# A change to a kernel

A Trainium2 kernel in raw Bass. Each change is traced through the code before it is run; then its result is given, and at the end why.

## The inputs

From the reference program:

~~~python
D_MODEL = 1024
BATCH = 1
SEQ = 512
DEPTH = 2
N_MIXERS = 2
N_A_LAYERS = (DEPTH + 1) // 2
N_B_LAYERS = DEPTH // 2
DIL_CONFIGS = ((128, 1), (512, 4), (2048, 16))
N_GROUPS = len(DIL_CONFIGS)
A_HEADS = 8
A_HEAD_DIM = 128
A_WIDTH = A_HEADS * A_HEAD_DIM
A_QKV_COLS = 3 * N_GROUPS * A_WIDTH
B_HEADS = 8
Q_LORA = 256
KV_LORA = 128
NOPE_DIM = 128
ROPE_DIM = 64
V_DIM = 128
QK_DIM = NOPE_DIM + ROPE_DIM
B_IN_COLS = Q_LORA + KV_LORA + ROPE_DIM
D_FF = 4 * D_MODEL
ROPE_THETA = 10000.0
EPS = 1e-6
Q_BLOCK = 128
NEG_FILL = -1e30
DEPTH_2 = 1
D_MIX = D_MODEL
D_ATTN = D_MIX // 2
D_LRU = D_MIX - D_ATTN
HEAD_DIM = 64
V_DIM_2 = 2 * HEAD_DIM
N_ATTN_HEADS = D_ATTN // V_DIM_2
N_LRU_BLOCKS = 8
LRU_BLOCK = D_LRU // N_LRU_BLOCKS
CONV_WIDTH = 4
CONV_PAD = (CONV_WIDTH // 2, CONV_WIDTH - 1 - CONV_WIDTH // 2)
LRU_C = 8.0
MIX_IN = 3 * D_ATTN + 2 * D_LRU
D_FF_2 = ((8 * D_MODEL // 3 + 127) // 128) * 128
N_SUB = 3
_first_inputs = second_inputs
def setup_inputs(seed=0):
    out = dict(first_inputs(seed))
    for name, value in second_inputs(seed + 1).items():
        if name != "x":
            out[name + "_2"] = value
    return out
def setup_inputs(seed=0):
    import zlib
    import numpy as np
    out = dict(_drawn_inputs(seed))
    spreads = {}
    factors = {'norm_mix': 3.663,
     'a_q_gain': 8.0,
     'a_k_gain': 8.0,
     'b_q_a_gain': 8.0,
     'b_kv_a_gain': 4.324,
     'b_q_gain': 8.0,
     'b_k_gain': 8.0,
     'b_ada_2': 4.08,
     'norm_g_2': 4.033,
     'lru_lambda_2': 25.167,
     'conv_w_2': 5.209,
     'conv_b_2': 8.0,
     'lru_w_gate_2': 5.924,
     'lru_b_gate_2': 8.0}
    for name, (base, spread) in spreads.items():
        noise = np.random.default_rng([zlib.crc32(name.encode()), seed]).standard_normal(out[name].shape)
        drawn = base * np.exp(spread * noise) if base else spread * noise
        out[name] = __import__('jax').numpy.asarray(drawn.astype(out[name].dtype))
    for name, factor in factors.items():
        out[name] = (out[name] * factor).astype(out[name].dtype)
    return out
~~~

## The kernel

This version passes the check below. Parts that the changes do not touch are left out, as marked.

~~~python
from contextlib import ExitStack
import numpy as np
import concourse.bass as bass
from concourse import mybir
F32 = mybir.dt.float32
F32R = mybir.dt.float32r
I32 = mybir.dt.int32
ALU = mybir.AluOpType
ACT = mybir.ActivationFunctionType
AX = mybir.AxisListType
P = 128
T = 512
RES = 4
D = 1024
KT = D // P
UNIT = KT * P
# ... lines 17 to 22 left out
FFN_CHUNKS = 4
HID = 22
HALF = HID // 2
# ... lines 26 to 28 left out
ROW = 4 * T
A_UNITS = HEADS * 9
U_A = 0
U_AO = U_A + A_UNITS
U_F0 = U_AO + KT
U_BIN = U_F0 + FFN_CHUNKS * 16
U_BQ = U_BIN + 4
U_BK = U_BQ + 3
U_BV = U_BK + 1
U_BO = U_BV + 1
U_F1 = U_BO + KT
U_S1 = U_F1 + FFN_CHUNKS * 16
U_MI = U_S1 + 2 * 3 * HALF
# ... lines 42 to 48 stand in the diff
def slot(u):
    if u < R2:
        return u % 3
    if u < R3:
        return (u - R2) % 4
    return ((R3 - R2) % 4 + (u - R3) % 3) % 4
def slot_use(u):
    return sum(slot(v) == slot(u) for v in range(u))
COLS = {}
def _cols():
    n = 0
    for name, width in (("norm_mix", 16), ("norm_ffn", 16), ("a_q_gain", 3), ("a_k_gain", 3),
                        ("b_q_a_gain", 2), ("b_kv_a_gain", 1), ("b_q_gain", 2), ("b_k_gain", 2),
# ... lines 62 to 68 left out
def build(nc, stream, x_in, cols_in, crow_in, lam_in, pos_in, ada_in, gate_in, rope_in, consts_in, mask_in, out, stop="all"):
    with ExitStack() as ctx:
# ... lines 71 to 88 left out
        raw = fixed("raw", [P, 4, UNIT])
        w_hi = fixed("w_hi", [P, 4, UNIT], F32R)
        w_lo = fixed("w_lo", [P, 4, UNIT], F32R)
# ... lines 92 to 143 left out
        s_hi = at("s_hi", [P, HALF, T], arena + 16 * KB, F32R)
        s_lo = at("s_lo", [P, HALF, T], arena + 38 * KB, F32R)
# ... lines 146 to 172 left out
        S = {}
        names = ("gz mm lo hi raw0 raw1 raw2 raw3 x_in0 x_in1 par_in tab_in msk_in pre_a pre_v pre_p btab gw_in cpos_in out_st "
# ... lines 175 to 185 left out
        CREDIT = {"mm": 3, "lo": 3, "A_mx": 2, "A_T": 2, "A_PV": 1, "A_pt": 2, "A_oL": 1,
                  "AD": 3, "ADc": 1, "F_x": 4, "F_s": 2, "F_lo": 2, "B_oL": 1}
        def after(name, idx):
            v = idx + 1 + CREDIT.get(name, 0)
            return S[name], (max(v, 0) if isinstance(v, int) else v)
# ... lines 191 to 196 left out
        def f32(t):
            return t.bitcast(F32)
        def tile_of(t, sl, w):
            return t[:, sl, w * P:(w + 1) * P]
        block = ctx.enter_context(nc.Block())
        def b_out(e):
            def ends_unit(f):
                return (f < 12 and f % 4 == 3) or f in (19, 27)
            if ends_unit(e):
                return after("mm", U_BQ + e // 4 if e < 12 else U_BK if e == 19 else U_BV)
            return after("B_out", sum(not ends_unit(f) for f in range(e)))
        def sum_event(nn, last=True):
            return sum(8 if n in (0, 5, 6) else 2 for n in range(nn + last)) - last
# ... lines 210 to 221 left out
        def sw_out(ph, half, o):
            if o == KT - 1:
                return after("mm", (U_S1, U_S2)[ph] + 33 * half + 32)
            return after("Sw_out", (2 * ph + half) * (KT - 1) + o)
        @block.sync
        def _(sp):
            def load_unit(u, sl, use0):
                sp.wait_ge(*after("lo", u - 3))
                sp.dma_start(raw[:, sl, :], stream[bass.ds(u, 1)].rearrange("a p n -> (a p) n")) \
                  .then_inc(S[f"raw{sl}"], 16)
            def load_ada(c, sl):
                sp.wait_ge(*after("AD", c - 3))
                sp.dma_start(ada_raw[:, sl, :], ada_in[bass.ds(c, 1)].rearrange("a p n -> (a p) n")) \
                  .then_inc(S[f"ada{sl}"], 16)
# ... lines 236 to 240 left out
            for u in range(3):
                load_unit(u, slot(u), 0)
# ... lines 243 to 247 left out
            with sp.Fori(1, A_UNITS // 3) as i:
                for j in range(3):
                    load_unit(i * 3 + j, j, 0)
            for u in range(U_AO, U_F0):
                load_unit(u, slot(u), 0)
            def ffn_loads(layer):
                sp.wait_ge(*after(("A_oL", "B_oL")[layer], HEADS - 1))
                sp.dma_start(crow[:], crow_in).then_inc(S["crow_in"], 16)
                with sp.Fori(0, FFN_CHUNKS) as i:
                    for j in range(16):
                        load_unit((U_F0, U_F1)[layer] + i * 16 + j, slot((U_F0, U_F1)[layer] + j), 0)
# ... lines 259 to 261 left out
            for u in range(U_BIN, U_F1):
                load_unit(u, slot(u), 0)
                if u == U_BIN + 3:
                    sp.wait_ge(*after("F_x", 31))
                    sp.dma_start(b_cos[:], rope_in[2]).then_inc(S["btab"], 16)
                    sp.dma_start(b_sin[:], rope_in[3]).then_inc(S["btab"], 16)
            ffn_loads(1)
            loop = (UNITS - U_S1) // 3
            with sp.Fori(0, loop) as i:
                for j in range(3):
                    load_unit(U_S1 + i * 3 + j, slot(U_S1 + j), 0)
            for u in range(U_S1 + 3 * loop, UNITS):
                load_unit(u, slot(u), 0)
            for k in range(KT):
                sp.wait_ge(*y_added(2, k))
                sp.dma_start(out[:, k, :], x[:, k, :]).then_inc(S["out_st"], 16)
            sp.wait_ge(S["out_st"], 16 * KT)
# ... lines 279 to 297 stand in the diff
                    half = slice(64 * par, 64 * par + 64)
                    pool.wait_ge(*after("P_sq", 4 * i + 2 * par))
# ... lines 300 to 320 stand in the diff
                    pool.wait_ge(*after("M_ge", t - 2))
                nc.gpsimd.tensor_tensor(z, m_gl[:, t, :], m_gl[:, t, :], ALU.mult).then_inc(S["M_gl"], 1)
                pool.wait_ge(*after("M_gl", 3 * t))
# ... lines 324 to 331 stand in the diff
                pool.wait_ge(*after("M_hs", 2 * t))
                pool.wait_ge(*after("M_ge", t))
                nc.gpsimd.tensor_tensor(m_gl[:, t, :].rearrange("p (r i) -> p r i", r=RES),
                                        m_gl[:, t, :].rearrange("p (r i) -> p r i", r=RES),
                                        m_h[:, t, :].rearrange("p (i r) -> p r i", r=RES), ALU.mult).then_inc(S["M_hs"], 1)
                pool.wait_ge(*after("M_hs", 2 * t + 1))
                nc.gpsimd.tensor_scalar(m_gl[:, t, :], m_gl[:, t, :], 0.5, None, ALU.mult).then_inc(S["M_rec"], 1)
            for t in range(4):
# ... lines 340 to 348 stand in the diff
            credits(pe, "mm", "A_T", "A_PV")
            def mm3(o, whi, wlo, xh, xl, start, stop):
                nc.tensor.matmul(o, whi, xh, start=start, stop=False)
                nc.tensor.matmul(o, whi, xl, start=False, stop=False)
                return nc.tensor.matmul(o, wlo, xh, start=False, stop=stop)
            def unit(u, sl, o, xh, xl, ready=None):
                pe.wait_ge(*after("lo", u))
                for k in range(KT):
                    if ready:
                        pe.wait_ge(*ready(k))
                    last = mm3(o, tile_of(w_hi, sl, k), tile_of(w_lo, sl, k), xh[:, k, :], xl[:, k, :], k == 0, k == KT - 1)
                last.then_inc(S["mm"], 1)
            def unit_pair(u, slots, outs, xh, xl, ready):
                pe.wait_ge(*after("lo", u + 1))
                for k in range(KT):
                    pe.wait_ge(*ready(k))
                    for sl, o in zip(slots, outs):
                        last = mm3(o, tile_of(w_hi, sl, k), tile_of(w_lo, sl, k), xh[:, k, :], xl[:, k, :], k == 0, k == KT - 1)
                        if k == KT - 1:
                            last.then_inc(S["mm"], 1)
# ... lines 369 to 381 left out
            def transposes(src, o, n):
                for b in range(n):
                    last = nc.tensor.transpose(o[:, b * P:(b + 1) * P], src[:, b * P:(b + 1) * P], ident[:])
                return last
            def a_post(h, j, par):
# ... lines 387 to 392 left out
                if j < 6:
                    pe.wait_ge(*after("A_sl", 6 * h + j))
                    c = slice((j % 2) * T, (j % 2 + 1) * T)
                    nc.tensor.matmul(bank(7), ones_r[:], w_hi[:, 3, c], start=True, stop=False)
                    nc.tensor.matmul(bank(7), ones_r[:], w_lo[:, 3, c], start=False, stop=True).then_inc(S["A_ms"], 1)
# ... lines 398 to 417 left out
            def a_values(g, r):
# ... lines 419 to 423 left out
                for b in (1, 2):
                    last = nc.tensor.matmul(bank(6, P, r * P), a_v[:, b, r * P:(r + 1) * P], a_pt[:, r, (b + 1) * P:(b + 2) * P],
                                            start=(r == 0 and b == 1), stop=(r == 3 and b == 2), skip_group_check=True)
                if r == 3:
                    out = bank(6).rearrange("p (r i) -> p r i", r=RES)
                    for t in range(4):
                        for c in range(2):
                            u = (t + c) % 4
                            last = nc.tensor.matmul(out[:, :, 32 * t:32 * t + 32], a_v[:, 0, u * P:(u + 1) * P],
                                                    a_pt[:, :, c * P + 32 * t:c * P + 32 * t + 32],
                                                    start=False, stop=(c == 1), skip_group_check=True)
                last.then_inc(S["A_PV"], 1)
            def a_head(h, par, project=True, attend=True):
                for j in range(9):
                    n = 9 * h + j
                    if project:
                        first = not attend
                        if first and j == 0:
                            unit_pair(U_A, (0, 1), (bank(0), bank(1)), h_hi, h_lo, norm_ready(0))
                        elif not first or j >= 2:
# ... lines 444 to 456 left out
            def outward(u0, xh, xl, ready, free, kind, nn):
                pe.wait_ge(*free(1))
                unit_pair(u0, (slot(u0), slot(u0 + 1)), (bank(0), bank(1)), xh, xl, ready)
                for o in range(2, KT):
                    pe.wait_ge(*free(o))
                    unit(u0 + o, slot(u0 + o), bank(o % 4), xh, xl)
                if kind == "Y":
                    collected_sums(kind, nn)
            def ffn(layer, i, first=False, last=False):
                u0 = (U_F0, U_F1)[layer]
                c = 4 * layer + i
                for j in range(16):
                    if first and j in (0, 2):
# ... lines 470 to 476 left out
                    sl = slot(u0 + j)
                    if j == 1:
                        unit_pair(u0 + 16 * i, (slot(u0), sl), (bank(0), bank(1)), *FFN_IN[layer], norm_ready(1 + 2 * layer))
                        if first:
                            collected_sums("N", 1 + 2 * layer)
                    elif 2 <= j < 8:
                        unit(u0 + 16 * i + j, sl, bank(j % 4), *FFN_IN[layer])
                    elif j >= 8:
                        unit(u0 + 16 * i + j, sl, bank(j % 4), f_hi, f_lo,
                             (lambda k: after("F_lo", 8 * c + k)) if j == 8 else None)
                if last and layer == 1:
                    collected_sums("N", 4)
            def swiglu(ph, half):
                u0 = (U_S1, U_S2)[ph] + 33 * half
                c = 2 * ph + half
                for n in range(30):
# ... lines 493 to 495 left out
                    elif e >= 0:
                        pe.wait_ge(*after("Sw_s", HALF * c + e // 2))
# ... lines 498 to 500 left out
                    if n < 2:
                        if n == 1:
                            unit_pair(u0, (slot(u0), slot(u0 + 1)), (bank(0), bank(1)), h_hi, h_lo, norm_ready((4, 6)[ph]))
                        continue
                    if n < 22:
                        unit(u0 + n, slot(u0 + n), o, h_hi, h_lo)
                        continue
                    d = n - 22
                    for k in range(HALF):
                        w = HALF * d + k
                        u = u0 + 22 + w // KT
                        if w % KT == 0:
                            pe.wait_ge(*after("lo", u))
                        if d == 0:
                            pe.wait_ge(*after("Sw_lo", HALF * c + k))
                        m = mm3(o, tile_of(w_hi, slot(u), w % KT), tile_of(w_lo, slot(u), w % KT),
                                s_hi[:, k, :], s_lo[:, k, :], k == 0, k == HALF - 1)
# ... lines 518 to 532 left out
            with pe.Fori(0, 3) as i:
# ... lines 534 to 537 left out
            outward(U_AO, a_oh, a_ol, lambda k: after("A_oL", k), lambda o: after("R_x", o - 4), "N", 1)
            ffn(0, 0, first=True)
            with pe.Fori(1, FFN_CHUNKS - 1) as i:
                ffn(0, i)
            ffn(0, FFN_CHUNKS - 1, last=True)
# ... lines 543 to 548 left out
            unit_pair(U_BIN, (slot(U_BIN), slot(U_BIN + 1)), (bank(0), bank(1)), h_hi, h_lo, norm_ready(2))
            collected_sums("N", 2)
            b_sum(0)
            for o in range(2, 4):
                pe.wait_ge(*after("F_x", 28 + o))
                unit(U_BIN + o, slot(U_BIN + o), bank(o), h_hi, h_lo)
# ... lines 555 to 559 left out
            for e in range(28):
                if e < 12:
                    tiles = [(U_BQ + (2 * e + k) // KT, (2 * e + k) % KT, k) for k in range(2)]
                elif e < 20:
                    tiles = [(U_BK, e - 12, 2)]
                u = tiles[0][0] if e < 20 else U_BV
# ... lines 566 to 569 left out
                pe.wait_ge(*after("lo", u))
# ... lines 571 to 575 left out
                if e < 20:
                    for n, (u, w, k) in enumerate(tiles):
                        m = mm3(o, tile_of(w_hi, slot(u), w), tile_of(w_lo, slot(u), w), b_lh[:, k, :], b_ll[:, k, :],
                                n == 0, n == len(tiles) - 1)
                else:
                    half, tok = divmod(e - 20, 4)
                    c = slice(tok * P, (tok + 1) * P)
                    whi, wlo = (w[:, slot(U_BV), half * 512:(half + 1) * 512] for w in (w_hi, w_lo))
# ... lines 584 to 596 left out
            def b_step(h, par, r, scores=True, turn=True, values=True):
# ... lines 598 to 611 left out
                if values:
# ... lines 613 to 618 left out
                    for b in range(RES):
                        last = nc.tensor.matmul(bank(4 + vp, P, rr * P), b_hv[:, vp, b * P:(b + 1) * P],
                                                b_pt[:, (r - 3) % 2, b * P:(b + 1) * P], start=(b == 0), stop=(b == 3))
                    last.then_inc(S["B_PV"], 1)
            def b_head(h, par, first=False, prepare=True):
                for r in range(4):
                    b_step(h, par, r, turn=not (first and r < 2), values=not (first and r < 3))
# ... lines 626 to 632 left out
            b_head(0, 0, first=True)
            with pe.Fori(0, 3) as i:
# ... lines 635 to 640 left out
            outward(U_BO, h_hi, h_lo, lambda k: after("B_oL", k), lambda o: after("R_x", 8 + o - 4), "N", 3)
            ffn(1, 0, first=True)
            with pe.Fori(1, FFN_CHUNKS - 1) as i:
                ffn(1, i)
            ffn(1, FFN_CHUNKS - 1, last=True)
# ... lines 646 to 670 left out
            for n in range(20):
                if n == 0:
                    unit_pair(U_MI, (slot(U_MI), slot(U_MI + 1)), (bank(0), bank(1)), h_hi, h_lo, norm_ready(5))
                if n >= 2:
                    pe.wait_ge(*after("M_ev", n - 2))
                    unit(U_MI + n, slot(U_MI + n), bank(n % 2), h_hi, h_lo)
# ... lines 677 to 682 left out
            def c_step(m, scores=True, turn=True, values=True):
                if scores:
                    hd, r = divmod(m, 4)
# ... lines 686 to 688 left out
                    for s in range(2):
                        half = slice(64 * s, 64 * s + 64)
                        last = nc.tensor.matmul(bank(2 * (m % 2) + s), m_qk[half, hd, r * P:(r + 1) * P], m_qk[half, 4 + hd, :],
                                                start=True, stop=True)
                    last.then_inc(S["C_S"], 1)
# ... lines 694 to 698 left out
                if values:
                    hd, r = divmod(m - 3, 4)
# ... lines 701 to 705 left out
                    for b in range(RES):
                        last = nc.tensor.matmul(bank(6, P, r * P), m_v[:, hd, b * P:(b + 1) * P],
                                                m_wt[:, (m - 3) % 2, b * P:(b + 1) * P], start=(b == 0), stop=(b == 3))
                    last.then_inc(S["C_PV"], 1)
# ... lines 710 to 721 left out
            outward(U_MO, h_hi, h_lo, mixed, lambda o: after("MO_y", o - 4), "Y", 1)
# ... lines 723 to 726 left out
        def _(act):
            A = nc.scalar.activation
            def split(u, u0=None, more=0):
                u0 = u if u0 is None else u0
                if u0 >= UNITS:
                    return
                act.wait_ge(S[f"raw{slot(u0)}"], 16 * (slot_use(u0) + more + 1))
                act.wait_ge(*after("mm", u - 3))
                A(w_hi[:, slot(u0), :], raw[:, slot(u0), :], ACT.Copy).then_inc(S["hi"], 1)
            def squares(nn, k, src, ready):
                act.wait_ge(*ready)
# ... lines 738 to 740 left out
            def collected_squares(kind, nn, k, src, ready):
                act.wait_ge(*ready)
# ... lines 743 to 749 left out
            def y_squares(yy, k, ready):
                collected_squares("Y", yy, k, y[:, k, :], ready)
# ... lines 752 to 770 left out
            def a_head(h, par, project=True, attend=True, h0=0):
                more = (h - h0) * 3
                for j in range(9):
                    n = 9 * h + j
                    if project:
# ... lines 776 to 789 left out
                        if j < 6:
# ... lines 791 to 795 left out
                            A(w_hi[:, 3, (j % 2) * T:(j % 2 + 1) * T], sq[:, j % 2, :], ACT.Copy).then_inc(S["A_sh"], 1)
# ... lines 797 to 815 left out
            def outward(u0, rx, nn):
                for o in range(KT):
                    split(u0 + o + 2)
# ... lines 819 to 826 left out
            def ffn(layer, i, first=False, last=False):
                u0 = (U_F0, U_F1)[layer]
                c = 4 * layer + i
                for j in range(16):
                    u = u0 + 16 * i + j
                    if first and j == 2:
# ... lines 833 to 835 left out
                    if last:
                        split(u + 2)
                    else:
                        split(u + 2, u0 + j + 2, 4 * i)
# ... lines 840 to 843 left out
                    if 1 <= j < 9:
                        act.wait_ge(*after("F_s", 8 * c + j - 1))
                        if j == 1:
                            act.wait_ge(*after("mm", u0 + 16 * i - 1))
                        A(f_hi[:, j - 1, :], f_s[:, (j - 1) % 2, :], ACT.Copy).then_inc(S["F_hi"], 1)
                    if last and j >= 9:
# ... lines 850 to 852 left out
                if last:
# ... lines 854 to 856 left out
            def swiglu(ph, half):
                u0 = (U_S1, U_S2)[ph] + 33 * half
                c = 2 * ph + half
                act.preload_act_table_set("silu_and_others")
                for j in range(33):
                    split(u0 + j + 2)
                    if j < 22 and j % 2 == 0:
                        q = HALF * c + j // 2
                        act.wait_ge(*after("mm", u0 + j))
                        act.wait_ge(*after("Sw_s", q - 2))
                        A(s_g[:, q % 2, :], bank(j % 6), ACT.Silu).then_inc(S["Sw_g"], 1)
                    if 2 <= j <= 22 and j % 2 == 0:
                        q = HALF * c + j // 2 - 1
                        act.wait_ge(*after("Sw_s", q))
                        if j == 2 and c > 0:
                            act.wait_ge(*after("mm", u0 - 1))
# ... lines 873 to 877 left out
                    for d in range(KT - 1):
                        if half == 1 and 22 + (HALF * d + HALF - 1) // KT == j - 1:
# ... lines 880 to 908 left out
            with act.Fori(0, 3) as i:
# ... lines 910 to 913 left out
            outward(U_AO, ("R_x", 0), 1)
            condition(0)
            ffn(0, 0, first=True)
            with act.Fori(1, FFN_CHUNKS - 1) as i:
                ffn(0, i)
            ffn(0, FFN_CHUNKS - 1, last=True)
            def b_evac(e):
# ... lines 921 to 926 left out
                else:
                    half, tok = divmod(e - 20, 4)
                    dst = b_v[:, tok, half * 512:(half + 1) * 512]
                return dst
            def b_lat_square(o):
                split(U_BIN + o + 2)
# ... lines 933 to 953 left out
            for e in range(0, 28, 2):
                if e in (0, 4, 8, 12, 20):
                    split({0: U_BK - 1, 4: U_BK, 8: U_BV, 12: U_BO, 20: U_BO + 1}[e])
# ... lines 957 to 990 left out
            def b_head(h, par, first=False, prepare=True):
                for r in range(4):
                    if r == 0 and prepare:
                        b_squares(h + 1)
                    b_step(h, par, r, turn=not (first and r < 2))
                    if r == 1 and prepare:
                        b_roots(h + 1)
                    if r == 3 and not first:
# ... lines 999 to 1001 left out
            b_head(0, 0, first=True)
            with act.Fori(0, 3) as i:
# ... lines 1004 to 1009 left out
            outward(U_BO, ("R_x", 8), 3)
            condition(1)
            ffn(1, 0, first=True)
            with act.Fori(1, FFN_CHUNKS - 1) as i:
                ffn(1, i)
            ffn(1, FFN_CHUNKS - 1, last=True)
# ... lines 1016 to 1029 left out
            def m_evac(n):
                u = U_MI + n
# ... lines 1032 to 1113 left out
            act.wait_ge(*after("mm", U_MO - 1))
# ... lines 1115 to 1130 left out
            for o in range(KT):
                split(U_MO + o + 2)
# ... lines 1133 to 1136 left out
            norm(6, U_MO + 7, lambda k: ada_col(2, 0, k))
# ... lines 1138 to 1141 left out
        def _(dve):
            V = nc.vector
            credits(dve, "A_mx", "A_oL", "AD", "ADc", "F_x", "F_s", "F_lo", "B_oL")
            def norm(nn, gain, shift=None, src=None):
                def low(k):
                    dve.wait_ge(*after("N_hi", 8 * nn + k))
                    if shift is None:
                        V.tensor_tensor(h_lo[:, k, :], nrm[:, k % 2, :], f32(h_hi[:, k, :]), ALU.subtract).then_inc(S["N_lo"], 1)
                    else:
                        V.scalar_tensor_tensor(out=h_lo[:, k, :], in0=nrm[:, k % 2, :], scalar=shift(k), in1=f32(h_hi[:, k, :]),
                                               op0=ALU.add, op1=ALU.subtract).then_inc(S["N_lo"], 1)
                dve.wait_ge(*after("N_rst", nn))
                for k in range(KT):
                    if k >= 2:
                        dve.wait_ge(*after("N_lo", 8 * nn + k - 2))
                    V.scalar_tensor_tensor(out=nrm[:, k % 2, :], in0=x[:, k, :], scalar=gain(k), in1=rst[:, 0, :],
                                           op0=ALU.mult, op1=ALU.mult).then_inc(S["N_s"], 1)
                    if k >= 1:
                        low(k - 1)
                low(7)
            def gained_low(nn, k, gain, to=FFN_IN[0]):
                dve.wait_ge(*after("N_hi", 8 * nn + k))
                V.scalar_tensor_tensor(out=to[1][:, k, :], in0=x[:, k, :], scalar=gain, in1=f32(to[0][:, k, :]),
                                       op0=ALU.mult, op1=ALU.subtract).then_inc(S["N_lo"], 1)
            def collect(kind, nn, k):
                dve.wait_ge(*after(kind + "_sq", 8 * nn + k))
# ... lines 1168 to 1173 stand in the diff
                ins.then_inc(S["pre_v"], 1)
# ... lines 1175 to 1180 stand in the diff
            dve.wait_ge(*after("pre_a", 2))
            link(V.tensor_scalar(u_, e_, 1.0, None, ALU.add))
            link(V.tensor_scalar(w_, u_, -1.0, None, ALU.add))
            link(V.tensor_scalar(z_, w_, 0.0, None, ALU.is_equal))
            link(V.tensor_tensor(w_, w_, z_, ALU.add))
            link(V.reciprocal(w_, w_))
            dve.wait_ge(*after("pre_a", 3))
            link(V.tensor_tensor(w_, w_, small[:, 16:24], ALU.mult))
            link(V.tensor_tensor(w_, w_, z_, ALU.add))
            link(V.tensor_tensor(w_, w_, e_, ALU.mult))
            link(V.tensor_scalar(z_, lam, -1.0, 0.0, ALU.mult, ALU.max))
            link(V.tensor_tensor(u_, w_, z_, ALU.add))
# ... lines 1193 to 1195 left out
            link(V.tensor_tensor(small[:, 57:58], small[:, 15:16], small[:, 14:15], ALU.subtract))
# ... lines 1197 to 1200 left out
            def a_rope(h, j, par):
# ... lines 1202 to 1204 left out
                dve.wait_ge(*after("A_rst", q))
                V.scalar_tensor_tensor(out=t1, in0=a_raw[:, (par + j) % 2, :], scalar=gain, in1=rst[:, j % 2, :],
                                       op0=ALU.mult, op1=ALU.mult).then_inc(S["A_qn"], 1)
                dve.wait_ge(*after("A_qn", q))
                V.tensor_tensor(t2, t1, a_cos[:], ALU.mult).then_inc(S["A_rt"], 1)
                V.tensor_tensor(a_t3[0:64, :], nrm[64:128, 0, :], a_sin[64:128, :], ALU.mult).then_inc(S["A_rt"], 1)
                V.tensor_tensor(a_t3[64:128, :], nrm[0:64, 0, :], a_sin[0:64, :], ALU.mult).then_inc(S["A_rt"], 1)
                dve.wait_ge(*after("A_rt", 3 * q + 2))
                if not isinstance(h, int) or h >= 2:
                    dve.wait_ge(*after("A_S", 4 * (h - 1)))
                if j == 3:
                    V.tensor_tensor(a_k0[:, par, 64:64 + T].rearrange("p (i r) -> p r i", r=RES), t2.rearrange("p (r i) -> p r i", r=RES),
# ... lines 1217 to 1225 stand in the diff
                V.tensor_tensor(w_lo[:, 3, c], sq[:, j % 2, :], f32(w_hi[:, 3, c]), ALU.subtract).then_inc(S["A_sl"], 1)
            def a_value(h, j):
                dve.wait_ge(*after("A_vt", 3 * h + j - 6))
                if not isinstance(h, int) or h >= 1:
                    dve.wait_ge(*after("A_PV", 4 * h - 1))
                V.tensor_copy(a_v[:, j - 6, :], bank(7)).then_inc(S["A_V"], 1)
            def a_head(h, par, project=True, attend=True):
                g = h - 1
                for j in range(9):
                    if attend and 1 <= j < 5:
                        m, s = 4 * g + j - 1, (j - 1) % 2
                        dve.wait_ge(*after("A_exp", m))
# ... lines 1238 to 1249 left out
                    if project:
                        low(9 * h + j + 2, (j + 2) % 3)
                    if project and 1 <= j < 7:
                        a_rope(h, j - 1, par)
                    if project and 7 <= j:
                        a_value(h, j - 1)
                    if attend and j == 0:
                        a_value(h - 1, 8)
                    if attend and j == 7:
                        dve.wait_ge(*after("A_oH", g))
                        gg = bass.ds(g, 1)
                        V.tensor_tensor(a_ol[:, gg, :].rearrange("p a n -> p (a n)"), bank(6),
                                        f32(a_oh[:, gg, :]).rearrange("p a n -> p (a n)"), ALU.subtract).then_inc(S["A_oL"], 1)
# ... lines 1263 to 1270 stand in the diff
                a_head(2 * i + 1, 1)
                a_head(2 * i + 2, 0)
            a_head(7, 1)
# ... lines 1274 to 1279 stand in the diff
                        gained_low(nn, o - 1, col("norm_ffn", 4 * (nn - 1) + o - 1), FFN_IN[nn // 2])
                    dve.wait_ge(*after("mm", u0 + o))
                    V.tensor_tensor(x[:, o, :], x[:, o, :], bank(o % 4), ALU.add).then_inc(S["R_x"], 1)
                gained_low(nn, 7, col("norm_ffn", 4 * (nn - 1) + 7), FFN_IN[nn // 2])
            def condition(layer):
                dve.wait_ge(*after("c_silu", 4 * layer))
                V.tensor_scalar(cexp[:], cexp[:], 1.0, None, ALU.add).then_inc(S["c_silu"], 1)
                dve.wait_ge(*after("c_silu", 4 * layer + 1))
                V.reciprocal(cexp[:], cexp[:]).then_inc(S["c_silu"], 1)
                dve.wait_ge(*after("c_silu", 4 * layer + 2))
                V.tensor_tensor(crow[:], crow[:], cexp[:], ALU.mult).then_inc(S["c_silu"], 1)
                dve.wait_ge(*after("c_silu", 4 * layer + 3))
            def ffn(layer, i, last=False):
                u0 = (U_F0, U_F1)[layer]
# ... lines 1294 to 1299 stand in the diff
                        V.tensor_tensor(f_s[:, j % 2, :], f_r[:, j % 2, :], bank(j % 4), ALU.mult).then_inc(S["F_s"], 1)
                    if 1 <= j < 9:
                        dve.wait_ge(*after("F_hi", 8 * c + j - 1))
                        V.tensor_tensor(f_lo[:, j - 1, :], f_s[:, (j - 1) % 2, :], f32(f_hi[:, j - 1, :]), ALU.subtract) \
                         .then_inc(S["F_lo"], 1)
                    if j < ADA_TILES:
                        dve.wait_ge(S[f"ada{j % 3}"], 16 * (3 * c + j // 3 + 1))
                        if j == 0:
                            dve.wait_ge(*after("ADc", c - 1))
                        V.tensor_tensor_reduce(out=ada_raw[:, j % 3, :], in0=ada_raw[:, j % 3, :], in1=crow[:], scale=1.0, scalar=0.0,
                                               op0=ALU.mult, op1=ALU.add, accum_out=small[:, j:j + 1]).then_inc(S["AD"], 1)
                    if j == 10:
                        dve.wait_ge(*after("AD", ADA_TILES * c + ADA_TILES - 1))
                        V.tensor_copy(ada[:, bass.ds(ADA_TILES * c, ADA_TILES)], small[:, 0:ADA_TILES]).then_inc(S["ADc"], 1)
                    if last and j >= 10:
                        collect("N", 2 + 2 * layer, j - 9)
                    if last and j >= 9 and layer == 0:
# ... lines 1317 to 1321 left out
                        if j == 8:
                            dve.wait_ge(*after("N_rst", 1 + 2 * layer))
                        dve.wait_ge(*after("F_x", 8 * c + o - 1))
                        V.tensor_tensor(nrm[:, 1, :], down, rst[:, 1, :], ALU.mult).then_inc(S["F_t"], 1)
                        dve.wait_ge(*after("F_t", 8 * c + o))
                        V.tensor_tensor(x[:, o, :], x[:, o, :], nrm[:, 1, :], ALU.add).then_inc(S["F_x"], 1)
                if last and layer == 0:
                    gained_low(2, 7, col("norm_mix", 15))
            outward(U_AO, 1)
            condition(0)
            with dve.Fori(0, FFN_CHUNKS - 1) as i:
                ffn(0, i)
# ... lines 1334 to 1339 stand in the diff
                b_latent(o)
            for t in range(3):
                if t == 2:
                    b_latent(3)
                dve.wait_ge(*after("BI_rst", max(t - 1, 0)))
                if t == 2:
                    dve.wait_ge(*after("BI_lo", 0))
                gain = col("b_q_a_gain", t) if t < 2 else col("b_kv_a_gain")
                V.scalar_tensor_tensor(out=nrm[:, t % 2, :], in0=b_lat[:, t, :], scalar=gain, in1=rst[:, t // 2, :],
                                       op0=ALU.mult, op1=ALU.mult).then_inc(S["BI_s"], 1)
                dve.wait_ge(*after("BI_hi", t))
                V.tensor_tensor(b_ll[:, t, :], nrm[:, t % 2, :], f32(b_lh[:, t, :]), ALU.subtract).then_inc(S["BI_lo"], 1)
            def b_rope(c):
# ... lines 1353 to 1359 left out
                V.tensor_tensor(dst, b_tmp[:], b_cos[:], ALU.mult).then_inc(S["B_t"], 1)
                dve.wait_ge(*after("B_rot", c))
                V.tensor_tensor(nrm[:, 0, :], bank(7), b_sin[:], ALU.mult).then_inc(S["B_t"], 1)
                dve.wait_ge(*after("B_t", 2 * c + 1))
                V.tensor_tensor(dst, dst, nrm[:, 0, :], ALU.add)
            dve.wait_ge(S["btab"], 32)
            for e in range(1, 28, 2):
                if e < 8:
                    dst = b_qn[:, e, :]
                elif e < 12:
                    dst = b_qr[:, e - 8, :]
                elif e < 20:
# ... lines 1372 to 1377 stand in the diff
                    b_rope({11: 0, 13: 1, 17: 2, 19: 3, 23: 4}[e])
            def head_tile(t, h):
                return t[:, h, :] if isinstance(h, int) else t[:, bass.ds(h, 1), :].rearrange("p a n -> p (a n)")
            def b_prepare(h, par):
                half = slice(64 * par, 64 * par + 64)
                dve.wait_ge(*after("P_rst", 2 * h))
                V.scalar_tensor_tensor(out=b_hq[:, par, 0, :], in0=head_tile(b_qn, h), scalar=col("b_q_gain", 0), in1=rst[:, 0, :],
                                       op0=ALU.mult, op1=ALU.mult).then_inc(S["P_op"], 1)
                V.tensor_tensor(b_hq[half, par, 1, :], b_qr[half, bass.ds((h - par) // 2, 1), :].rearrange("p a n -> p (a n)"),
                                rst[half, 0, :], ALU.mult).then_inc(S["P_op"], 1)
                dve.wait_ge(*after("P_rst", 2 * h + 1))
                V.scalar_tensor_tensor(out=b_hk[:, par, 0, :], in0=head_tile(b_kn, h), scalar=col("b_k_gain", 0), in1=rst[:, 1, :],
# ... lines 1390 to 1410 left out
            def b_output(h, par):
                dve.wait_ge(*after("B_oH", h))
                V.tensor_tensor(head_tile(h_lo, h), bank(4 + par), f32(head_tile(h_hi, h)), ALU.subtract).then_inc(S["B_oL"], 1)
            def b_head(h, par, first=False, prepare=True):
                for r in range(4):
# ... lines 1416 to 1418 left out
                    elif not first:
# ... lines 1420 to 1426 left out
                    if r == 3 and not first:
                        b_output(h - 1, 1 - par)
            b_key_sum(0)
            dve.wait_ge(*after("mm", U_BV))
            b_prepare(0, 0)
            b_value(0, 0)
            b_head(0, 0, first=True)
            with dve.Fori(0, 3) as i:
# ... lines 1435 to 1439 left out
            outward(U_BO, 3)
            condition(1)
            with dve.Fori(0, FFN_CHUNKS - 1) as i:
# ... lines 1443 to 1472 left out
                step(V.tensor_scalar(c_ang[:], c_ang[:], col("freq"), None, ALU.mult))
            def reduced(s):
                red = c_red[:, s, :]
                step(V.tensor_scalar(c_k[:], c_ang[:], 0.15915494309189535, 0.25 * (1 - s), ALU.mult, ALU.add))
                step(V.tensor_scalar(c_k[:], c_k[:], ROUND, None, ALU.add))
                step(V.tensor_scalar(c_k[:], c_k[:], -ROUND, None, ALU.add))
                for n, part in enumerate(TWO_PI):
                    step(V.scalar_tensor_tensor(out=red, in0=c_k[:], scalar=-part, in1=c_ang[:] if n == 0 else red,
                                                op0=ALU.mult, op1=ALU.add))
                if s == 0:
                    step(V.tensor_scalar(red, red, 1.5707963267948966, None, ALU.add))
                V.tensor_scalar(red, red, -3.1415925, 3.1415925, ALU.max, ALU.min).then_inc(S["tb_v"], 1)
# ... lines 1485 to 1495 stand in the diff
                        reduced(jj // 2 - 2)
                    dve.wait_ge(*after("Sw_g", q))
                    dve.wait_ge(*after("mm", u0 + 2 * jj + 1))
                    if jj >= 2:
# ... lines 1500 to 1508 stand in the diff
                    o = bank((22 + d) % 6)
                    if half == 0:
                        V.tensor_copy(y[:, d, :], o).then_inc(S["Sw_y"], 1)
                    else:
                        V.tensor_tensor(y[:, d, :], y[:, d, :], o, ALU.add).then_inc(S["Sw_y"], 1)
            def post_norm(yy):
                dve.wait_ge(*after("Y_rst", yy))
                for k in VECTOR_TILES:
                    V.tensor_tensor(y[:, k, :], y[:, k, :], rst[:, 1, :], ALU.mult).then_inc(S["Y_x"], 1)
                    dve.wait_ge(*y_added(yy, k, 0))
                    V.tensor_tensor(x[:, k, :], x[:, k, :], y[:, k, :], ALU.add).then_inc(S["Y_x"], 1)
            swiglu(0, 0)
# ... lines 1521 to 1558 left out
                dve.wait_ge(*after("M_sqrt", e))
                dve.wait_ge(*after("M_bx", 2 * e))
                V.tensor_tensor(m_b[:, t, :], m_b[:, t, :], m_m[:, t, :], ALU.mult).then_inc(S["M_bx"], 1)
            def m_scan(d, t):
                e = 4 * d + t
                dve.wait_ge(*after("M_bx", 2 * e + 1))
                if d == 0:
                    V.tensor_tensor_scan(m_h[:, t, :], m_a[:, t, :], m_b[:, t, :], 0.0, ALU.mult, ALU.add).then_inc(S["M_h"], 1)
                else:
                    V.tensor_tensor_scan(m_m[:, t, ::-1], m_a[:, t, ::-1], m_b[:, t, ::-1], 0.0, ALU.mult, ALU.add) \
                     .then_inc(S["M_h"], 1)
            def m_gelu(t):
                dve.wait_ge(*after("M_th", t))
# ... lines 1572 to 1577 stand in the diff
                    for t in range(4):
                        m_inputs(1, t)
                if n >= 16:
                    dve.wait_ge(*after("M_vt", n - 16))
                    V.tensor_copy(m_v[:, n - 16, :], bank(7)).then_inc(S["M_V"], 1)
                if 4 <= n < 8:
                    m_conv(n - 4)
                if n in (8, 10, 14, 15):
                    m_gelu((8, 10, 14, 15).index(n))
                if n == 11:
                    for t in range(4):
                        m_squash(0, t)
                if n in (12, 13):
# ... lines 1591 to 1618 left out
            def c_low(hd):
                dve.wait_ge(*after("C_hi", hd))
                V.tensor_tensor(h_lo[:, hd, :], nrm[:, hd % 2, :], f32(h_hi[:, hd, :]), ALU.subtract).then_inc(S["C_lo"], 1)
            for m in range(17):
                if m < 16:
                    c_max(m)
                if m >= 1:
                    c_weights(m - 1)
                if m % 2 and m < 8:
                    m_scan(1, m // 2)
                if m >= 9 and m % 4 == 1:
                    c_norm(m // 4 - 2)
                if m >= 10 and m % 4 == 2:
                    c_low(m // 4 - 2)
            c_norm(2)
            c_low(2)
# ... lines 1635 to 1640 stand in the diff
                V.tensor_copy(y[:, o, :], bank(o % 4)).then_inc(S["MO_y"], 1)
            post_norm(1)
            norm(6, ada_col(2, 1), ada_col(2, 0))
            swiglu(1, 0)
            swiglu(1, 1)
            post_norm(2)
def table(d):
    freqs = np.float32(10000.0) ** (-np.arange(0, d, 2, dtype=np.float32) / np.float32(d))
    ang = np.arange(T, dtype=np.float32)[None, :] * freqs[:, None]
    return np.cos(ang).astype(np.float32), np.sin(ang).astype(np.float32)
def by_residue(a):
    return np.ascontiguousarray(a.reshape(a.shape[:-1] + (T // RES, RES)).swapaxes(-1, -2).reshape(a.shape))
def constants():
# ... lines 1654 to 1656 left out
    for m in range(P):
        b, w = divmod(m, 64)
# ... lines 1659 to 1690 left out
def kernel(**inputs):
# ... lines 1692 to 1714 left out
    def swiglu_units(w_in, w_out):
        up = units_by_column(w_in).reshape(2, HID, P, UNIT)
        down = tiles(w_out)
        for c in range(2):
            parts.append(up[:, HALF * c:HALF * (c + 1)].transpose(1, 0, 2, 3).reshape(-1, P, UNIT))
            parts.append(units_of(down[HALF * c:HALF * (c + 1)].transpose(1, 0, 2, 3).reshape(-1, P, P)))
# ... lines 1721 to 1726 left out
    assert stream.shape == (UNITS, P, UNIT), stream.shape
# ... lines 1728 to 1768 left out
~~~

## The check

Each version is built for the chip and then run in the instruction-level simulator with its race detector on. The run must end, and the outputs must be finite and agree with the reference within bounds. A version can fail by a data race, a semaphore race, a deadlock, NaN or inf, wrong values, a read of memory that it has not written, or a refusal by the build. The simulator fills memory that was never written with NaN and refuses most reads of bytes that still belong to an earlier tile. The race detector takes semaphore waits and drains, with what follows from them, as order. Queue order serves between TensorE's matmuls and transposes, except in the row-tile case below; on another engine it does not order a compute instruction's write after an earlier compute instruction's read, whatever the distance. It also counts as data races, when nothing orders them, two engines on one PSUM bank and 32-partition quadrant, reads included; two matmuls from different row tiles of one tiling mode into one bank and quadrant; and two Pool instructions in which different Q7 cores both read or both write the same 16 partitions, the cores being counted from each operand's start partition. A wait on an engine's compute instruction covers its earlier compute instructions. Most reads of SBUF or PSUM bytes last written under another tensor's name are refused, padding included.

## Change 1, to the kernel above

~~~diff
--- before.py
+++ after.py
@@ -42,7 +42,6 @@
 U_MO = U_MI + 20
 U_S2 = U_MO + KT
 UNITS = U_S2 + 2 * 3 * HALF
-GELU = U_MI + 6
 PRE_V = 16
 R2 = U_AO
 R3 = U_S1
@@ -279,19 +278,6 @@
         @block.gpsimd
         def _(pool):
             credits(pool, "lo")
-            def low(u, sl):
-                pool.wait_ge(*after("hi", u))
-                nc.gpsimd.tensor_tensor(w_lo[:, sl, :], raw[:, sl, :], f32(w_hi[:, sl, :]), ALU.subtract) \
-                  .then_inc(S["lo"], 1)
-            def lows(first, end, n):
-                turns = (end - first) // n
-                with pool.Fori(0, turns) as i:
-                    for j in range(n):
-                        low(first + i * n + j, slot(first + j))
-                for u in range(first + turns * n, end):
-                    low(u, slot(u))
-            pool.wait_ge(*after("lo", U_AO + 1))
-            lows(U_AO + 2, U_BO + 2, 4)
             pool.wait_ge(*after("B_sqr", 3))
             with pool.Fori(0, HEADS // 2) as i:
                 for par in range(2):
@@ -300,21 +286,14 @@
                     nc.gpsimd.tensor_tensor(sq[half, 0, :], sq[half, 0, :],
                                             b_sqr[half, bass.ds(i, 1), :].rearrange("p a n -> p (a n)"), ALU.add) \
                       .then_inc(S["P_sa"], 1)
-            lows(U_BO + 2, R3, 4)
             def post_norm(yy):
                 pool.wait_ge(*after("Y_rst", yy))
                 for k in POOL_TILES:
                     nc.gpsimd.tensor_tensor(y[:, k, :], y[:, k, :], rst[:, 1, :], ALU.mult).then_inc(S["Y_p"], 1)
                     pool.wait_ge(*y_added(yy, k, 0))
                     nc.gpsimd.tensor_tensor(x[:, k, :], x[:, k, :], y[:, k, :], ALU.add).then_inc(S["Y_p"], 1)
-            lows(R3, U_MI + 2, 3)
             post_norm(0)
-            lows(U_MI + 2, GELU, 4)
-            for u in range(GELU, GELU + 9):
-                low(u, slot(u))
-                t, odd = divmod(u - GELU, 2)
-                if t == 4 or odd:
-                    continue
+            for t in range(4):
                 z = m_wt[:, t % 2, :]
                 pool.wait_ge(*after("M_ev", 4 + t))
                 if t >= 2:
@@ -324,8 +303,6 @@
                 nc.gpsimd.tensor_scalar(z, z, 0.044715, 1.0, ALU.mult, ALU.add).then_inc(S["M_gl"], 1)
                 pool.wait_ge(*after("M_gl", 3 * t + 1))
                 nc.gpsimd.tensor_tensor(z, z, m_gl[:, t, :], ALU.mult).then_inc(S["M_gl"], 1)
-            for u in range(GELU + 9, U_MO + 2):
-                low(u, slot(u))
             for t in range(4):
                 pool.wait_ge(*after("M_h", 4 + t))
                 nc.gpsimd.tensor_tensor(m_h[:, t, :], m_h[:, t, :], m_m[:, t, :], ALU.add).then_inc(S["M_hs"], 1)
@@ -340,9 +317,7 @@
                 pool.wait_ge(*after("M_rh", t))
                 nc.gpsimd.tensor_tensor(h_lo[:, 4 + t, :], m_gl[:, t, :], f32(h_hi[:, 4 + t, :]), ALU.subtract) \
                   .then_inc(S["M_rl"], 1)
-            lows(U_MO + 2, U_S2 + 2, 3)
             post_norm(1)
-            lows(U_S2 + 2, UNITS, 3)
             post_norm(2)
         @block.tensor
         def _(pe):
@@ -1168,6 +1143,9 @@
                 if k >= 2:
                     dve.wait_ge(*collected(kind, nn, k - 1))
                 V.tensor_tensor(nrm[:, 0, :], sq[:, 0, :] if k == 1 else nrm[:, 0, :], sq[:, k % 2, :], ALU.add).then_inc(S[kind + "_ac"], 1)
+            def low(u, sl):
+                dve.wait_ge(*after("hi", u))
+                V.tensor_tensor(w_lo[:, sl, :], raw[:, sl, :], f32(w_hi[:, sl, :]), ALU.subtract).then_inc(S["lo"], 1)
             pre = [0]
             def link(ins):
                 pre[0] += 1
@@ -1175,6 +1153,8 @@
                 dve.wait_ge(S["pre_v"], pre[0])
             dve.wait_ge(S["par_in"], 48)
             link(V.tensor_tensor(small[0:64, 12:14], small[0:64, 8:12:2], small[0:64, 9:12:2], ALU.mult))
+            low(0, 0)
+            low(1, 1)
             norm(0, lambda k: col("norm_mix", k))
             e_, u_, w_, z_ = small[:, 24:32], small[:, 32:40], small[:, 40:48], small[:, 48:56]
             lam = cols[:, COLS["lru_lambda"][0]:COLS["lru_lambda"][0] + 8]
@@ -1217,9 +1197,6 @@
                                     a_t3[:].rearrange("p (r i) -> p r i", r=RES), ALU.add).then_inc(S["A_rope"], 1)
                 else:
                     V.tensor_tensor(a_qk[:, par, j if j < 3 else j - 1, :], t2, a_t3[:], ALU.add).then_inc(S["A_rope"], 1)
-            def low(u, sl):
-                dve.wait_ge(*after("hi", u))
-                V.tensor_tensor(w_lo[:, sl, :], raw[:, sl, :], f32(w_hi[:, sl, :]), ALU.subtract).then_inc(S["lo"], 1)
             def a_square_low(h, j):
                 dve.wait_ge(*after("A_sh", 6 * h + j))
                 c = slice((j % 2) * T, (j % 2 + 1) * T)
@@ -1263,8 +1240,6 @@
             V.memset(a_k0[:, :, 0:64], 0.0)
             V.memset(a_k0[:, :, 64 + T:], 0.0).then_inc(S["A_pad"], 1)
             dve.wait_ge(S["tab_in"], 16 * 4)
-            low(0, 0)
-            low(1, 1)
             a_head(0, 0, attend=False)
             dve.wait_ge(S["msk_in"], 16)
             with dve.Fori(0, 3) as i:
@@ -1274,6 +1249,7 @@
             a_head(8, 0, project=False)
             def outward(u0, nn):
                 for o in range(KT):
+                    low(u0 + o + 2, slot(u0 + o + 2))
                     if o >= 2:
                         collect("N", nn, o - 1)
                     if o >= 1:
@@ -1294,6 +1270,7 @@
                 c = 4 * layer + i
                 for j in range(16):
                     u = u0 + 16 * i + j
+                    low(u + 2, slot(u + 2) if last else slot(u0 + j + 2))
                     if j < 8:
                         dve.wait_ge(*after("F_r", 8 * c + j))
                         dve.wait_ge(*after("F_lo", 8 * c + j - 2))
@@ -1334,6 +1311,7 @@
             ffn(0, FFN_CHUNKS - 1, True)
             dve.wait_ge(*after("N_rst", 2))
             def b_latent(o):
+                low(U_BIN + o + 2, slot(U_BIN + o + 2))
                 dve.wait_ge(*after("mm", U_BIN + o))
                 V.tensor_tensor(b_lat[:, o, :], bank(o), rst[:, 1, :], ALU.mult).then_inc(S["BI_ev"], 1)
             for o in range(3):
@@ -1372,6 +1350,9 @@
                     dst = b_kn[:, e - 12, :]
                 else:
                     dst = b_v[:, (e - 20) % 4, (e - 20) // 4 * 512:((e - 20) // 4 + 1) * 512]
+                if e in (1, 5, 9, 13, 21):
+                    u = {1: U_BK - 1, 5: U_BK, 9: U_BV, 13: U_BO, 21: U_BO + 1}[e]
+                    low(u, slot(u))
                 dve.wait_ge(*b_out(e))
                 V.tensor_copy(dst, bank(e % 4)).then_inc(S["B_ed"], 1)
                 if e in (11, 13, 17, 19, 23):
@@ -1485,11 +1466,18 @@
             def swiglu(ph, half):
                 c = 2 * ph + half
                 u0 = (U_S1, U_S2)[ph] + 33 * half
-                def low(q, jj):
+                def product_low(q, jj):
                     dve.wait_ge(*after("Sw_hi", q))
                     V.tensor_tensor(s_lo[:, jj, :], s_s[:, q % 2, :], f32(s_hi[:, jj, :]), ALU.subtract).then_inc(S["Sw_lo"], 1)
+                ready = u0 + 2
+                def lows(end):
+                    nonlocal ready
+                    while ready < min(end, UNITS):
+                        low(ready, slot(ready))
+                        ready += 1
                 for jj in range(HALF):
                     q = HALF * c + jj
+                    lows(u0 + 2 * jj + 3)
                     if c == 0 and jj == 2:
                         angles()
                     if c == 0 and jj in (4, 6):
@@ -1500,9 +1488,11 @@
                         dve.wait_ge(*after("Sw_lo", q - 2))
                     V.tensor_tensor(s_s[:, q % 2, :], s_g[:, q % 2, :], bank((2 * jj + 1) % 6), ALU.mult).then_inc(S["Sw_s"], 1)
                     if jj >= 1:
-                        low(q - 1, jj - 1)
-                low(HALF * c + HALF - 1, HALF - 1)
+                        product_low(q - 1, jj - 1)
+                    lows(u0 + 2 * jj + 4)
+                product_low(HALF * c + HALF - 1, HALF - 1)
                 for d in range(KT):
+                    lows(min(u0 + 22 + (HALF * d + HALF - 1) // KT + 2, u0 + 35))
                     if half == 1 and d >= 2:
                         collect("Y", 2 * ph, d - 1)
                     dve.wait_ge(*sw_out(ph, half, d))
@@ -1572,6 +1562,7 @@
                 V.scalar_tensor_tensor(out=m_gl[:, t, :], in0=m_wt[:, t % 2, :], scalar=1.0, in1=m_gl[:, t, :],
                                        op0=ALU.add, op1=ALU.mult).then_inc(S["M_ge"], 1)
             for n in range(20):
+                low(U_MI + n + 2, slot(U_MI + n + 2))
                 if 8 <= n < 16:
                     m_rope(n)
                 if n == 19:
@@ -1635,6 +1626,7 @@
             c_norm(3)
             c_low(3)
             for o in range(KT):
+                low(U_MO + o + 2, slot(U_MO + o + 2))
                 if o >= 2:
                     collect("Y", 1, o - 1)
                 dve.wait_ge(*after("mm", U_MO + o))
~~~

### Trace

1. The hunks, in order.
   - Constant `GELU` is deleted.
   - Pool loses `low` and `lows` (readers of `raw` and `w_hi`, writers of `w_lo`, incrementers of `lo`) and the wait on `lo` for U_AO+1. It keeps `credits(pool, "lo")`, `P_sa`, `post_norm`, gelu on `m_wt`/`m_gl`, and the `M_h` products. The gelu loop becomes `for t in range(4)`.
   - DVE: `low(u, sl)` is defined earlier, and `low(0, 0)`, `low(1, 1)` move ahead of `norm(0)`.
   - DVE gains `low` in `outward`, `ffn`, `b_latent`, the `e` loop, the 20-step `U_MI` loop and the `U_MO` loop.
   - DVE `swiglu`: its inner `low` is renamed `product_low`, and a helper `lows(end)` with counter `ready` is added.

2. Pool, after the removal. Could a kept Pool access have relied on a removed wait? `P_sa` waits `P_sq` and `B_sqr`. `post_norm` waits `Y_rst`, which stands behind the collected squares of `y`. Gelu waits `M_ev` 4+t and, for t≥2, `M_ge` t-2. The `m_h` adds wait `M_h` 4+t. Each kept block still has its own producer waits, so nothing printed loses its order. The addresses of `m_wt` are left out, but `M_ev` 4 follows `mm` of U_MI+4, after the SwiGLU matmuls.

3. Operand legality of the new DVE work: `V.tensor_tensor(w_lo[:, sl, :], raw[:, sl, :], f32(w_hi[:, sl, :]), ALU.subtract)` has two SBUF inputs on all 128 partitions, so both start in quadrant 0. It is the form already used for the A units. For memory order, `hi`(u) follows `raw`(u) and `mm`(u-3), so the PE has finished with the slot's previous tenant before `w_lo` is rewritten. That closes.

4. Names. `norm` has its own `low(k)`, local to it. The clash in `swiglu` is removed by `product_low`. `lows` calls the outer `low` and declares `nonlocal ready`. No wrong function is called.

5. Coverage of units, since `lo` is a plain count and a gap would shift every later wait.
   - Start: 0, 1. `a_head`: `9 * h + j + 2`, h 0..7, gives 2..73; U_AO=72, so through U_AO+1.
   - `outward(U_AO)`: U_AO+2..U_AO+9 = U_F0+1.
   - `ffn(0)`: U_F0+2..U_F0+65 = U_BIN+1. Slots: 16 is a multiple of 4, so `slot(u0 + j + 2)` holds on middle trips, and `last` uses `slot(u + 2)`.
   - `b_latent` 0..3: U_BIN+2..U_BIN+5 = U_BQ+1. The `e` loop: U_BQ+2, U_BK, U_BV, U_BO, U_BO+1.
   - `outward(U_BO)` and `ffn(1)`: through U_F1+65 = U_S1+1.
   
   No gap or repeat so far.

6. Coverage in `swiglu(0, 0)`, u0=U_S1. There are 33 units (22 up, 11 down), so the call must supply u0+2..u0+34; the next call starts `ready = u0 + 2` on its own u0, which is the old u0+35. The first trip gives `lows(u0 + 3)`: u0+2, then `lows(u0 + 4)`: u0+3. At jj=10 the last is `lows(u0 + 24)`: through u0+23. In the `d` loop the end is `u0 + 22 + (11*d + 10)//8 + 2`:
   - d=0: 10//8=1, end 25. d=1: 2, 26. d=2: 4, 28. d=3: 5, 29.
   - d=4: 6, 30. d=5: 8, 32. d=6: 9, 33. d=7: 87//8=10, end 34.
   
   `while ready < min(end, UNITS)` stops before the end, so the last unit made is u0+33. The cap `u0 + 35` is never reached. Is u0+34 made elsewhere? The whole `d` loop is printed, and the next call's `ready` passes over it. Left-out lines are unchanged and served a program in which Pool made these units. Unit U_S1+34 is skipped.

7. Consequence inside `swiglu(0, 1)`, u0'=U_S1+33. The count is short by one. DVE makes u0'+2: `hi`(u0'+2) needs `mm`(u0'-1), which is reachable. That increment satisfies the PE's wait for u0'+1, so `unit_pair(u0', ...)` runs with the new `w_hi` but the previous tenant's `w_lo` for u0'+1. Those values are wrong in the low part. Does it also hang here? At jj=1 DVE makes u0'+4 before waiting for `mm`(u0'+3), whose lagged wait is met by exactly that unit. In the `d` loop, units through the needed one plus one are made: d=7 needs u0'+32 and has u0'+33. It squeezes through.

8. The same end skips u0'+34 = U_S1+67 = U_MI+1. The count is now short by two. All units 0..U_MI exist except one, so there have been U_MI lows.
   - PE at n=0: `unit_pair(U_MI, ...)` waits `after("lo", U_MI + 1)`, which needs U_MI+2 lows.
   - DVE at n=0: `low(U_MI + 2, ...)`. SP's load waits lo(U_MI-1), needing U_MI lows: met. `hi` needs `mm`(U_MI-1): met. Lows become U_MI+1.
   - The missing low is at n=1: `low(U_MI + 3, ...)` waits `hi`(U_MI+3), and ACT's split waits `act.wait_ge(*after("mm", u - 3))`, that is `mm`(U_MI).
   - `mm`(U_MI) comes only from the `unit_pair` that is waiting.

9. Can anything else break that ring? The lines in the loop between n=0 and n=1 are partly left out. They can only add waits; no printed increment of `lo` exists outside DVE and Pool's initial credits. PE needs one more low, DVE's next low needs `hi`(U_MI+3), ACT needs `mm`(U_MI), and the PE is stopped. The cycle holds on every schedule.

10. Remaining place: in the `U_MO` loop, `low(U_MO + o + 2, ...)` continues U_MI+21 properly. It lies behind the stop.

11. Weighing. The stale `w_lo` of step 7 would disturb values, but the outputs are compared only after the run ends. Its accesses remain ordered by `hi` and `mm`, so no data race precedes the stop. The two skipped units leave PE, ACT and DVE waiting on each other at the start of the mixer projection. The forecast is a hang there.

Verdict before the run: it deadlocks (chance of passing: 3 in 100).

### Result

The version deadlocked.

~~~text
DeadlockException: Deadlock detected!
simulate(): machine quiescent with 26 timeline(s) still parked — deadlock:
  core 0 I-13387: parked on SemWait { wait: SyncWait { sync_type: semaphore, id: 101, ant_name: Some("mm"), wait_mode: sem_ge_imm, wait_value: Some(295), wait_reg: None }, receive_overhead_ns: 8 }
  core 0 I-16812: parked on SemWait { wait: SyncWait { sync_type: semaphore, id: 103, ant_name: Some("hi"), wait_mode: sem_ge_imm, wait_value: Some(295), wait_reg: None }, receive_overhead_ns: 7 }
  core 0 I-17760: parked on SemWait { wait: SyncWait { sync_type: semaphore, id: 102, ant_name: Some("lo"), wait_mode: sem_ge_reg, wait_value: None, wait_reg: Some("SP_tmp_686") }, receive_overhead_ns: 0 }
[cut]
~~~

## Trying a fix

Steps 6 and 8 found it. With U_MI=291, `mm` 295 (three credits) is ACT's wait for unit 291 before `hi`(294); `hi` 295 is DVE's `low(U_MI + 3, ...)`; SP's `lo` bound is a register, and the list is cut. The `d` loop must reach u0+34.

~~~diff
--- before.py
+++ after.py
@@ -1493,5 +1493,5 @@
                 product_low(HALF * c + HALF - 1, HALF - 1)
                 for d in range(KT):
-                    lows(min(u0 + 22 + (HALF * d + HALF - 1) // KT + 2, u0 + 35))
+                    lows(min(u0 + 22 + (HALF * d + HALF - 1) // KT + 3, u0 + 35))
                     if half == 1 and d >= 2:
                         collect("Y", 2 * ph, d - 1)
~~~

At d=7 the end becomes u0+35, so u0+34 is made in every call that has a successor; `UNITS` bounds the last. Each low now waits for `mm` of the unit before the one that ends product d; the PE can reach it before DVE evacuates d. ACT's earlier squares need tiles already evacuated and sums already collected. What remains is a fault in left-out mixer lines, or an order problem that the stop hid. Chance of passing: 83 in 100.

The patched version passed the check.

The run confirms that reaching u0+34 cures the deadlock; the patched version was not run on a chip. One bound serves all four `swiglu` calls, and nothing of the change is given up. The forecast's "Each low now waits" holds only for a trip's last low: at d=2, u0+27 waits for `mm` of u0+24. Its remark on "ACT's earlier squares" rested on left-out lines.

## Why change 1 failed

`after("lo", u)` compares a plain count, so a wait stands for unit u only while every earlier unit has been made. Before the change, Pool's `lows(R3, U_MI + 2, 3)` kept this by a plain range across `swiglu(0, 0)` and `swiglu(0, 1)`. A chip would hang too (not run): the Trainium skill's page on debugging hangs counts unsatisfiable semaphore waits among their usual causes.

The trace in hindsight. The forecast was right. Steps 6 and 8 decided it, and both hold. Step 2 rested on the left-out body of `m_evac` for what `M_ev` implies, and step 9 allowed for left-out lines in the mixer loop; the result settles the latter doubt. Step 7's second fault, stale `w_lo` read for U_S1+34, follows from the code, but no run shows it, since the stop comes before any comparison. The patched version makes that unit, so it does not have it.

To carry over. When production of counted units moves into a helper with an exclusive end, compute the last index of each section and the first index of the next; one skipped unit shifts every later wait on a plain counter.
